# A change to a kernel

A Trainium2 kernel in raw Bass. Each change is traced through the code before it is run; then its result is given, and at the end why.

## The inputs

From the reference program:

~~~python
D_MODEL = 1024
BATCH = 1
SEQ = 1024
DEPTH = 1
HEAD_DIM = 64
N_HEADS_DIL = 8
N_HEADS_SB = 8
DIL_WIDTH = N_HEADS_DIL * HEAD_DIM
SB_WIDTH = N_HEADS_SB * HEAD_DIM
DIL_PATTERNS = ((128, 1), (512, 4), (2048, 16))
BLOCK = 128
ROPE_THETA = 500000.0
ROPE_DIM = HEAD_DIM // 4
N_MEM = 256
N_HEADS_MEM = 4
MEM_HEAD_DIM = 128
MEM_WIDTH = N_HEADS_MEM * MEM_HEAD_DIM
D_FF = -(-(8 * D_MODEL) // (3 * 256)) * 256
IN_COLS = 3 * DIL_WIDTH + 3 * SB_WIDTH + 2 * D_MODEL
RMS_EPS = 1e-6
MAX_POS_OFFSET = 1024
kernel_name = "hybrid_dilated_stickbreak_gated_block"
_drawn_inputs = setup_inputs
def setup_inputs(seed: int = 0) -> dict:
    key = jax.random.key(seed)
    ks = jax.random.split(key, 20)
    def w(k, shape):
        return jax.random.normal(k, shape, jnp.float32) * (shape[-2] ** -0.5)
    def gain(k, shape):
        return 1.0 + 0.01 * jax.random.normal(k, shape, jnp.float32)
    x = jax.random.normal(ks[0], (BATCH, SEQ, D_MODEL), jnp.float32)
    mem = jax.random.normal(ks[1], (BATCH, N_MEM, D_MODEL), jnp.float32)
    offs = jax.random.randint(ks[2], (BATCH, 1), 0, MAX_POS_OFFSET, dtype=jnp.int32)
    positions = offs + jnp.arange(SEQ, dtype=jnp.int32)[None, :]
    return {
        "x": x,
        "mem": mem,
        "positions": positions,
        "g_mix": gain(ks[3], (DEPTH, D_MODEL)),
        "w_in": w(ks[4], (DEPTH, D_MODEL, IN_COLS)),
        "w_up_a": w(ks[5], (DEPTH, DIL_WIDTH, D_MODEL)),
        "w_up_b": w(ks[6], (DEPTH, SB_WIDTH, D_MODEL)),
        "w_out": w(ks[7], (DEPTH, D_MODEL, D_MODEL)),
        "g_mem_q": gain(ks[8], (DEPTH, D_MODEL)),
        "g_mem_kv": gain(ks[9], (DEPTH, D_MODEL)),
        "w_q_mem": w(ks[10], (DEPTH, D_MODEL, MEM_WIDTH)),
        "w_kv_mem": w(ks[11], (DEPTH, D_MODEL, 2 * MEM_WIDTH)),
        "w_o_mem": w(ks[12], (DEPTH, MEM_WIDTH, D_MODEL)),
        "g_ffn": gain(ks[13], (DEPTH, D_MODEL)),
        "w_ffn_gate": w(ks[14], (DEPTH, D_MODEL, D_FF)),
        "w_ffn_up": w(ks[15], (DEPTH, D_MODEL, D_FF)),
        "w_ffn_down": w(ks[16], (DEPTH, D_FF, D_MODEL)),
        "g_final": gain(ks[17], (D_MODEL,)),
    }
def setup_inputs(seed=0):
    import zlib
    import numpy as np
    out = dict(_drawn_inputs(seed))
    spreads = {}
    factors = {'g_mix': 8.0, 'g_mem_q': 8.0, 'g_mem_kv': 8.0, 'g_ffn': 7.79, 'g_final': 5.751}
    for name, (base, spread) in spreads.items():
        noise = np.random.default_rng([zlib.crc32(name.encode()), seed]).standard_normal(out[name].shape)
        drawn = base * np.exp(spread * noise) if base else spread * noise
        out[name] = __import__('jax').numpy.asarray(drawn.astype(out[name].dtype))
    for name, factor in factors.items():
        out[name] = (out[name] * factor).astype(out[name].dtype)
    return out
~~~

## The kernel

This version passes the check below. Parts that the changes do not touch are left out, as marked.

~~~python
from contextlib import ExitStack
import concourse.bass as bass
from concourse import mybir
ALU = mybir.AluOpType
ACT = mybir.ActivationFunctionType
F32 = mybir.dt.float32
F32R = mybir.dt.float32r
I32 = mybir.dt.int32
AX_X = mybir.AxisListType.X
P = 128
T = 1024
D = 1024
KT = D // P
HALF = 512
NB = T // P
HD = 64
PAIRS = 4
NM = 256
# ... lines 19 to 31 left out
N_CHUNKS = len(CHUNKS)
N_A = N_CHUNKS // 2
LAG = 3
SLOTS = N_CHUNKS + LAG + 1
QUERIES = 2 * NB
def width(s):
    return CHUNKS[s][3] * P
def opens(s):
    _, b, c, n = CHUNKS[s]
    return c + n == b + 1
def closes(s):
    return 0 <= s < N_CHUNKS and CHUNKS[s][2] == 0
def query(s):
    return sum(closes(r) for r in range(s))
def siblings(s):
    return [s] if opens(s) else [s - 1, s]
class Plan:
    def __init__(self, names, passes, transposes):
        self.names = names
        self.units = {n: 2 * k for k, n in enumerate(names)}
        self.tile = {n: k for k, n in enumerate(names)}
        self.fill = [[] for _ in range(SLOTS)]
        self.end = {}
        self.turned = {}
        todo = [(n, half, p) for n in names for half in range(2) for p in range(3)]
        assert len(passes) == SLOTS and sum(passes) == len(todo)
        for s in range(SLOTS):
            for _ in range(passes[s]):
                n, half, p = todo.pop(0)
                self.fill[s].append((n, half, p))
# ... lines 62 to 68 stand in the diff
            self.after[engine][slot].append(what)
        for n in names:
            s = self.end[(n, 1)]
            if n in ("KB", "QB"):
                then("act", s + 2, "hi", n)
                then("dve", s + 3, "lo", n)
# ... lines 75 to 92 stand in the diff
SPLIT_NUMBER = {"KB": 3, "QB": 4, "QA": 5, "KA": 6, "TB": 3, "TA": 5}
HEAD_TILES = 3
HEAD_UNITS = 2 * HEAD_TILES
def blk(n, size=P):
    return slice(n * size, (n + 1) * size)
def build(nc, xT, memT, positions, gains, weights, ident_d, rope_d, bias_d, mask_d, outT):
    with ExitStack() as ctx:
        gates_d = nc.dram_tensor("gates_scratch", [2 * KT, P, T], F32, kind="Internal").ap()
        kv_d = nc.dram_tensor("memory_kv_scratch", [4, P, T], F32, kind="Internal").ap()
        o_d = nc.dram_tensor("o_scratch", [KT, P, T], F32, kind="Internal").ap()
# ... lines 103 to 109 left out
        n_hi = keep("n_hi", [P, KT, T], F32R)
        n_lo = keep("n_lo", [P, KT, T], F32R)
        rms = keep("rms", [P, T], F32)
        ident = keep("ident", [P, P], F32)
# ... lines 114 to 118 left out
        def phase(*tensors):
            with ExitStack() as p:
                return [p.enter_context(nc.sbuf_tensor(n, s, d)) for n, s, d in tensors]
        (x_f, sq0, pos_i, ang, rnd, mem_f, mem_r, mg_hi, mg_lo, mem_sq, k_f) = phase(
            ("x_f", [P, KT, T], F32), ("sq0", [P, 2, T], F32), ("pos_i", [P, T], I32), ("ang", [P, T], F32),
            ("rnd", [P, 2, T], F32), ("mem_f", [P, KT, NM], F32), ("mem_r", [P, NM], F32),
            ("mg_hi", [P, KT, NM], F32R), ("mg_lo", [P, KT, NM], F32R), ("mem_sq", [P, KT, NM], F32),
            ("k_f", [P, NM], F32))
        (_, vm_out, _, km_out) = phase(
            ("pad_x", [P, KT // 2, T], F32), ("vm_out", [P, 2, 2, MH * P], F32R),
# ... lines 129 to 142 stand in the diff
        (m_hi, m_lo, _, g_a, g_b, y_a, y_b) = phase(
            ("m_hi", [P, KT, T], F32R), ("m_lo", [P, KT, T], F32R), ("pad_g", [P, EARLY_H, T], F32),
            ("g_a", [P, 2, T], F32), ("g_b", [P, 2, T], F32),
            ("y_a", [P, 4, HALF], F32), ("y_b", [P, 2, HALF], F32))
        (_, h, sq, q_t) = phase(
            ("pad_m", [P, 2 * KT, T], F32), ("h", [P, KT, T], F32), ("sq", [P, T], F32), ("q_t", [P, T], F32))
        (qm_hi, qm_lo, km, vm, p_m, pm_hi, pm_lo) = phase(
            ("qm_hi", [P, MH, T], F32R), ("qm_lo", [P, MH, T], F32R),
            ("km", [P, 2, MH, NM], F32R), ("vm", [P, 2, 2, MH * P], F32R),
            ("p_m", [P, 3, 2, NM], F32), ("pm_hi", [P, 2, 2, 2 * P], F32R), ("pm_lo", [P, 2, 2, 2 * P], F32R))
        (a_hi, a_lo, g_f, u_f) = phase(
            ("a_hi", [P, 2, T], F32R), ("a_lo", [P, 2, T], F32R),
# ... lines 155 to 161 stand in the diff
        w_rounded, w_split, w_begun = sem("w_rounded"), sem("w_split"), sem("w_begun")
        bank_full, bank_free = sem("bank_full"), sem("bank_free")
        act_step, dve_step = sem("act_step"), sem("dve_step")
        squared, summed, mean_full, rms_raw, rms_ready = (
            sem("squared"), sem("summed"), sem("mean_full"), sem("rms_raw"), sem("rms_ready"))
        nhi_ready, nlo_ready = sem("nhi_ready"), sem("nlo_ready")
        ang_ready, sin_ready = sem("ang_ready"), sem("sin_ready")
        swap_in, rope_done = [sem("swap_q"), sem("swap_k")], sem("rope_done")
        qk_hi_s, qk_lo_s = sem("qk_hi"), sem("qk_lo")
        vt_full, vt_hi_s, vt_lo_s = sem("vt_full"), sem("vt_hi"), sem("vt_lo")
# ... lines 172 to 174 left out
        mask_ready, soft_ready, arg_ready = sem("mask_ready"), sem("soft_ready"), sem("arg_ready")
        pt_full, pt_hi_s, pt_lo_s, av_full = sem("pt_full"), sem("pt_hi_s"), sem("pt_lo_s"), sem("av_full")
        o_low_s, o_sum_s, o_out = sem("o_low_s"), sem("o_sum_s"), [sem(f"o_out{n}") for n in range(2)]
# ... lines 178 to 193 left out
        B_ROUND = B_MIX + HEAD_UNITS
        BANKS_ROUND = 2 * len(ROUND.names)
# ... lines 196 to 223 left out
        def _(sp):
# ... lines 225 to 232 left out
            sp.dma_start(ident[:], ident_d).then_inc(ident_in, 16)
            sp.dma_start(bias_A[:], bias_d).then_inc(bias_in, 16)
            sp.dma_start(mask_B[:], mask_d).then_inc(bias_in, 16)
# ... lines 236 to 241 left out
        def _(pool):
            def split(b, loaded, tile_free, number):
# ... lines 244 to 247 left out
                for part in range(2):
                    at = blk(part, HALF)
                    ins = pool.tensor_scalar(w_hi[:, b, at], stage[:, b, at], 1.0, 1.0, ALU.mult, ALU.mult)
                ins.then_inc(w_rounded, 1)
                pool.wait_ge(w_rounded, number)
                for part in range(4):
                    at = blk(part, 2 * P)
                    ins = pool.tensor_tensor(w_lo[:, b, at], stage[:, b, at], w_hi[:, b, at].bitcast(F32), ALU.subtract)
# ... lines 256 to 261 left out
            for c in range(2 * KT):
# ... lines 263 to 265 left out
                pool.tensor_tensor(part, part, sq[:, blk(c % 2, HALF)], ALU.add).then_inc(summed, 1)
        @block.tensor
        def _(pe):
            def passes(bank, units, mv_hi, mv_lo, which, ks, first, last, wait=None):
# ... lines 270 to 285 left out
            def begin_tile(number):
                pe.wait_ge(w_split, number)
            def product(bank, b, half, which=(0, 1, 2), hi=None, lo=None, wait=None):
                hi, lo = hi or n_hi, lo or n_lo
# ... lines 290 to 292 left out
            def mean(number, halves=range(2)):
                pe.wait_ge(summed, number)
# ... lines 295 to 340 left out
            def unit_pass(tile_number, buffer, half, p, banks_read):
                if p == 0:
                    if half == 0:
                        begin_tile(tile_number)
                    pe.wait_ge(bank_free, banks_read)
                lead, last = product(ps[:, half, :], buffer, half, (p,))
                if p == 0 and half == 0:
# ... lines 348 to 356 stand in the diff
                bank = i * BANKS_ROUND + B_ROUND
                def logits(s):
                    m, qb, c, _ = CHUNKS[s]
                    at = slice(c * P, c * P + width(s))
                    q_hi, q_lo, k_hi, k_lo = qk[m]
                    if s == 0:
# ... lines 363 to 369 stand in the diff
                    for n, (a, b) in enumerate(((q_hi, k_hi), (q_hi, k_lo), (q_lo, k_hi))):
                        for h in range(2):
                            hs = slice(h * HD, (h + 1) * HD)
                            ins = pe.matmul(ps[:, 2 + h, 0:width(s)], a[hs, blk(qb)], b[hs, at],
                                            start=(n == 0), stop=(n == 2 and not diagonal))
                    if diagonal:
                        for h in range(2):
                            ins = pe.matmul(ps[:, 2 + h, width(s) - P:width(s)], ident_r[:], mask_r[:],
                                            start=False, stop=True)
                    ins.then_inc(logits_full, 1)
                def transposes(s):
                    pe.wait_ge(p_ready, base + (s + 1))
                    if s:
                        pe.wait_ge(pt_lo_s, base + s)
                    for h in range(2):
                        for n in range(CHUNKS[s][3]):
                            ins = pe.transpose(ps_t[:, h, n, :], rows[:, s % 4, h, blk(n)], ident[:])
# ... lines 387 to 408 stand in the diff
                    if s < N_CHUNKS:
                        logits(s)
                    if 0 <= s - LAG - 1 < N_CHUNKS:
                        attend(s - LAG - 1)
                    if 0 <= s - LAG < N_CHUNKS:
                        transposes(s - LAG)
# ... lines 415 to 422 stand in the diff
                            unit_pass(i * TILES_IN + (tile + 1), tile % 2, half, p, bank + (unit - 1))
            for tile in range(3):
                for half in range(2):
                    for p in range(3):
                        unit_pass(W_MIX + tile + 1, tile % 2, half, p, B_MIX + max(0, 2 * tile + half - 1))
            pe.wait_ge(kv_lo_s, 2 * MH)
            for half in range(2):
# ... lines 430 to 436 stand in the diff
            pe.wait_ge(o_lo_s, KT // 2)
            pe.wait_ge(bank_free, B_GATED)
            with pe.Fori(0, KT // 2) as i:
                for b in range(2):
                    begin_tile(i * 2 + (W_GATED + b + 1))
                    for c in range(4):
# ... lines 443 to 446 left out
                        pe.wait_ge(bank_free, i * 8 + (B_GATED + n - 3))
                        lead, last = passes(
                            ps[:, n % 4, :], lambda k: (b, k * P), lambda k: n_hi[:, k, blk(half, HALF)],
                            lambda k: n_lo[:, k, blk(half, HALF)], (0, 1, 2), range(4 * m, 4 * m + 4), True, True)
# ... lines 451 to 453 left out
            with pe.Fori(0, KT // 2) as i:
                for b in range(2):
                    begin_tile(i * 2 + (W_OUT + b + 1))
                    for half in range(2):
                        n = 2 * b + half
                        pe.wait_ge(bank_free, i * 4 + (B_OUT + n - 3))
# ... lines 460 to 468 left out
            def q_pass(t, half, which, wait=None):
                p = which[0]
                if p == 0:
                    if half == 0:
                        begin_tile(W_QM + t + 1)
                    pe.wait_ge(bank_free, B_QM + 2 * t + half - (1 if t else 3))
# ... lines 475 to 483 left out
            pe.wait_ge(bank_free, B_QM)
# ... lines 485 to 523 left out
            pe.wait_ge(bank_free, B_OM)
            pe.wait_ge(om_lo, MU)
            with pe.Fori(0, KT // 4) as i:
                for b in range(2):
                    begin_tile(i * 2 + (W_OM + b + 1))
                    for c in range(4):
                        n = 4 * b + c
                        pe.wait_ge(bank_free, i * 8 + (B_OM + n - 3))
# ... lines 532 to 538 left out
            def wide(b, start, ring_at, wait=None):
                for half in range(2):
                    pe.wait_ge(bank_free, start + (half - 3))
# ... lines 542 to 548 left out
            def down(tile, buffer, start, ring_at):
                for n in range(KT):
# ... lines 551 to 553 left out
                    for half in range(2):
                        c = 2 * n + half
                        pe.wait_ge(bank_free, start + (c - 3))
# ... lines 557 to 586 left out
            for c in range(4):
                pe.wait_ge(bank_free, B_END + c - 3)
# ... lines 589 to 592 left out
            for c in range(2 * KT):
                if c < 4:
                    _, last = last_down(c, (1,), True)
                else:
                    if c == 4:
                        begin_tile(W_END + 2)
                    pe.wait_ge(bank_free, B_END + c - 3)
# ... lines 600 to 607 left out
        def _(act):
# ... lines 609 to 617 left out
            def factors(number):
                if number == 1:
                    act.wait_ge(bank_free, B_MIX)
                else:
                    act.wait_ge(rms_raw, number - 1)
                step(act.activation(rms[:], rms[:], ACT.Ln))
                act.activation(rms[:], rms[:], ACT.Exp, scale=-0.5).then_inc(rms_ready, 1)
            def kv_hi(t):
                if t < MH:
                    act.wait_ge(k_f_ready, t + 1)
                    act.activation(km_out[:, 0, t, :], k_f[:], ACT.Copy).then_inc(kv_hi_s, 1)
                else:
# ... lines 630 to 632 left out
                    act.activation(vm_out[:, 0, mt, blk(pair, NM)], ps[:, 2 + t % 6, 0:NM], ACT.Copy,
                                   scale=r_col[:, mt:mt + 1]).then_inc(kv_hi_s, 1)
# ... lines 635 to 640 left out
            for k in range(KT):
# ... lines 642 to 647 left out
                if k == 3:
                    act.wait_ge(mrms_raw, 1)
                    step(act.activation(mem_r[:], mem_r[:], ACT.Ln))
                    act.activation(mem_r[:], mem_r[:], ACT.Exp, scale=-0.5).then_inc(mrms, 1)
                if k in KEYS_AT:
                    kv_hi(KEYS_AT.index(k))
# ... lines 654 to 666 left out
                act.dma_start(kv_d[2 + a], vm_out[:, a, :, :].rearrange("p m n -> p (m n)").bitcast(F32)).then_inc(kv_out, 16)
            act.wait_ge(kv_out, 64)
            def swap_dma(n, src):
                for head in (0, HD):
                    for to, of in ((0, 8), (8, 0)):
                        act.dma_start(swap[head + to:head + to + 8, :], raw[head + of:head + of + 8, src, :]
                                      ).then_inc(swap_in[n], 16)
# ... lines 674 to 692 stand in the diff
                def row_of(s):
                    return rows[:, s % 4, :, 0:width(s)]
                def exponentials(s):
                    act.wait_ge(max_ready, i * NB + (query(s) + 1))
                    for kind, r in enumerate(siblings(s)):
                        for h in range(2):
                            row, c = rows[:, r % 4, h, 0:width(r)], query(s) % 2 * 2 + h
                            ins = act.activation(row, row, ACT.Exp, scale=HD ** -0.5, bias=stat[:, 1, c:c + 1],
                                                 accum_out=stat[:, 2 + kind, c:c + 1])
                    ins.then_inc(exp_ready, 1)
                def normalise(s):
                    act.wait_ge(inv_ready, i * NB + (query(s) + 1))
                    for r in siblings(s):
                        for h in range(2):
                            row, c = rows[:, r % 4, h, 0:width(r)], query(s) % 2 * 2 + h
                            ins = act.activation(row, row, ACT.Copy, scale=stat[:, 5, c:c + 1])
                        ins.then_inc(p_ready, 1)
                def scaled(s):
                    act.wait_ge(logits_full, base + (s + 1))
                    act.activation(row_of(s), ps[:, 2:4, 0:width(s)], ACT.Copy, scale=HD ** -0.5).then_inc(logits_free, 1)
                def softplus_rest(s):
                    e = e_row[:, s % 2, :, 0:width(s)]
                    n = i * (2 * N_A) + (STEPS_ACT + 2 * (s - N_A))
# ... lines 716 to 718 left out
                    act.activation(e, e, ACT.Exp, scale=-1.0).then_inc(act_step, 1)
                    act.wait_ge(act_step, n + 2)
                    act.activation(e, e, ACT.Ln, bias=1.0).then_inc(soft_ready, 1)
                def weights_of(s):
                    act.wait_ge(arg_ready, i * N_A + (s - N_A + 1))
                    act.activation(row_of(s), row_of(s), ACT.Exp).then_inc(p_ready, 1)
                for s in range(SLOTS + 2):
                    if N_A <= s < N_CHUNKS:
                        scaled(s)
                    u = s - LAG
                    if 0 <= u < N_CHUNKS:
                        n = CHUNKS[u][3]
                        act.wait_ge(pt_full, base + (u + 1))
                        act.activation(pt[:, :, 0:n, 0, :], ps_t[:, :, 0:n, :], ACT.Copy).then_inc(pt_hi_s, 1)
# ... lines 733 to 746 stand in the diff
                        softplus_rest(s)
                    for what, name, *rest in plan.after["act"][s]:
                        unit = plan.units.get(name)
                        if what == "swap":
                            act.wait_ge(bank_free, bank + (unit + 2))
                            if name == "KA":
                                act.wait_ge(rope_done, i * 2 + 3)
                            swap_dma(RAW[name], RAW[name])
                        elif what == "hi":
                            if name[1] == "A":
                                act.wait_ge(rope_done, i * 2 + (3 + RAW[name]))
                            else:
                                act.wait_ge(bank_free, bank + (unit + 2))
                            round_hi(name)
                        elif what == "store":
                            m = int(name[1])
                            act.wait_ge(bank_free, bank + (unit + 2))
                            act.dma_start(gates_d[bass.ds(i * 4 + m, 1), :, :].rearrange("o p n -> p (o n)"),
                                          raw[:, RAW[name], :]).then_inc(gate_out[m % 2], 16)
                    u = s - LAG - 2
                    if closes(u):
                        store_o(i, u)
                    if plan is LAST and s in LOAD_O:
                        act.wait_ge(bank_full, B_GATED)
                        for b in range(2):
                            act.wait_ge(o_out[b], 16 + 16 * (QUERIES // 2 * i + QUERIES // 4))
                        for k in LOAD_O[s]:
                            act.dma_start(n_lo[:, k, :].bitcast(F32), o_d[k]).then_inc(tile_in[k], 16)
                    if plan is LAST and s in ROUND_O:
                        round_o(ROUND_O[s])
            def round_o(k):
                act.wait_ge(tile_in[k], 32)
                act.activation(n_hi[:, k, :], n_lo[:, k, :].bitcast(F32), ACT.Copy).then_inc(o_hi_s, 1)
            def store_o(i, s):
                m, qb, _, _ = CHUNKS[s]
                u = query(s)
                act.wait_ge(o_sum_s, i * QUERIES + (u + 1))
                dst = o_d[bass.ds(i + 4 * "AB".index(m), 1), :, blk(qb)].rearrange("o (h d) q -> d (o h) q", h=2)
                act.dma_start(dst, o_sum[:, u % 2, :, :]).then_inc(o_out[u % 2], 16)
            STEPS_ACT = steps[0]
            act.wait_ge(bias_in, 32)
# ... lines 788 to 793 stand in the diff
            steps[0] += PAIRS * 2 * N_A
            def load_gates(j, b):
                for g, at in ((g_a, 0), (g_b, KT)):
                    act.dma_start(g[:, b, :], gates_d[bass.ds(j + at, 1), :, :].rearrange("o p n -> p (o n)")
                                  ).then_inc(g_in[b], 16)
            for b in range(2):
                act.wait_ge(o_out[b], PAIRS * QUERIES // 2 * 16 + 16)
# ... lines 801 to 810 left out
            def gated(i, more):
                for b in range(2):
# ... lines 813 to 815 left out
                    for half in range(2):
                        act.wait_ge(y_ready, i * 4 + (2 * b + half + 1))
                        apart(act)
                        act.activation(m_hi[:, bass.ds(i * 2 + b, 1), blk(half, HALF)].rearrange("p o n -> p (o n)"),
                                       y_a[:, 2 * b + half, :], ACT.Copy).then_inc(m_hi_s, 1)
# ... lines 821 to 830 left out
            def next_operand(j, number, g, banks):
                act.wait_ge(bank_free, banks)
# ... lines 833 to 836 left out
                act.activation(nj, hj, ACT.Copy, scale=gj).then_inc(nhi_ready, 1)
                act.wait_ge(summed, number + (KT + 1))
# ... lines 839 to 848 left out
            def q_round(t):
                act.wait_ge(bank_free, B_QM + 2 * t + 2)
                act.activation(qm_hi[:, t, :], q_t[:], ACT.Copy).then_inc(qm_hi_s, 1)
            q_round(0)
            for s in range(MU + 4):
                if s < MU:
                    act.wait_ge(mx_ready, s + 1)
                    for j in range(2):
                        c = 2 * (s % 2) + j
                        ins = act.activation(p_m[:, s % 3, j, :], ps[:, 2 + s % 2, blk(j, NM)], ACT.Exp,
                                             scale=P ** -0.5, bias=stat[:, 1, c:c + 1], accum_out=stat[:, 2, c:c + 1])
# ... lines 860 to 868 left out
                if 0 <= u < MU:
                    hd, qp = divmod(u, HU)
                    act.wait_ge(mav_full, u + 1)
                    act.activation(qm_hi[:, hd, blk(qp, 2 * P)], ps[:, 6 + u % 2, 0:2 * P], ACT.Copy).then_inc(om_hi, 1)
# ... lines 873 to 879 left out
            def hidden(f, gate_out_of_psum, number):
                act.wait_ge(bank_free, gate_out_of_psum)
                act.activation(g_f[:, f, :], g_f[:, f, :], ACT.Silu).then_inc(silu_ready, 1)
                act.wait_ge(hidden_ready, number)
                act.activation(a_hi[:, f, :], u_f[:, f, :], ACT.Copy).then_inc(a_hi_s, 1)
# ... lines 885 to 890 left out
            def last_factors(half):
# ... lines 892 to 894 left out
                act.activation(part, part, ACT.Exp, scale=-0.5).then_inc(rms_ready, 1)
            def store(half, k):
                act.wait_ge(out_ready, half * KT + k + 1)
                act.dma_start(outT[k][:, blk(half, HALF)], h[:, k, blk(half, HALF)]).then_inc(out_done, 16)
            for c in range(2 * KT):
                half, j = divmod(c, KT)
                act.wait_ge(bank_free, B_END + c + 1)
                if c >= 2:
                    act.wait_ge(summed, 3 * KT + c)
                act.activation(sq[:, blk(c % 2, HALF)], h[:, j, blk(half, HALF)], ACT.Square).then_inc(squared, 1)
# ... lines 905 to 913 left out
        def _(dve):
# ... lines 915 to 921 left out
            def raw_factors(number):
                dve.wait_ge(mean_full, 2 * number - 2)
                dve.tensor_scalar(rms[:], flat(ps[:, 6:8, :]), EPS, None, ALU.add).then_inc(rms_raw, 1)
# ... lines 925 to 928 left out
            for k in range(KT):
                dve.wait_ge(mg_hi_s, k + 1)
                dve.scalar_tensor_tensor(mg_lo[:, k, :], mem_f[:, k, :], gain[:, G_MEMKV + k:G_MEMKV + k + 1],
                                         mg_hi[:, k, :].bitcast(F32), ALU.mult, ALU.subtract).then_inc(mg_lo_s, 1)
# ... lines 933 to 942 left out
            def kv_lo(t):
                bank = ps[:, 2 + t % 6, 0:NM]
                if t < MH:
# ... lines 946 to 950 left out
                    dve.tensor_tensor(k_f[:], bank, mem_r[:], ALU.mult).then_inc(k_f_ready, 1)
# ... lines 952 to 961 left out
            for k in range(KT):
                dve.wait_ge(nhi_ready, k + 1)
                dve.scalar_tensor_tensor(n_lo[:, k, :], x_f[:, k, :], gain[:, G_MIX + k:G_MIX + k + 1],
                                         n_hi[:, k, :].bitcast(F32), ALU.mult, ALU.subtract).then_inc(nlo_ready, 1)
# ... lines 966 to 968 left out
                dve.tensor_tensor(rms[:], rms[:], sq0[:, k % 2, :], ALU.add).then_inc(summed, 1)
                if k == 2:
                    dve.wait_ge(mmean, 1)
                    dve.tensor_scalar(mem_r[:], ps[:, 7, 0:NM], EPS, None, ALU.add).then_inc(mrms_raw, 1)
# ... lines 973 to 982 left out
            dve.tensor_scalar(rnd[:, 1, :], rnd[:, 1, :], -1.0, pi / 2, ALU.mult, ALU.add).then_inc(ang_ready, 1)
# ... lines 984 to 986 left out
            for half in range(2):
                dve.tensor_scalar(rms[:, blk(half, HALF)], ps[:, half, :], EPS, None, ALU.add).then_inc(bank_free, 1)
            dve.wait_ge(sin_ready, 2)
            step(dve.memset(swap[:], 0.0))
            for b in range(2):
                dve.memset(o_sum[:, b, :, :], 0.0).then_inc(o_out[b], 16)
            for b in range(2):
                dve.memset(raw[:, b, 0:1], 0.0).then_inc(gate_out[b], 16)
# ... lines 995 to 997 left out
            def read_out(name, half, bank_unit):
                dve.wait_ge(bank_full, bank_unit + 1)
                dve.tensor_tensor(raw[:, RAW[name], blk(half, HALF)], ps[:, half, :], rms[:, blk(half, HALF)],
                                  ALU.mult).then_inc(bank_free, 1)
            def lo_part(name, number, filled):
                dst, hi = qk[name[1]][1 if name[0] == "Q" else 3], qk[name[1]][0 if name[0] == "Q" else 2]
                dve.wait_ge(bank_free, filled)
                dve.wait_ge(qk_hi_s, number)
                dve.tensor_tensor(dst[:], raw[:, RAW[name], :], hi[:].bitcast(F32), ALU.subtract).then_inc(qk_lo_s, 1)
            def rope(src, swapped, follow, parts=range(3)):
                x = raw[:, src, :]
                if 0 in parts:
                    dve.wait_ge(swap_in[src], swapped)
                    follow(dve.tensor_tensor(swap[:], swap[:], sin_t[:], ALU.mult))
                if 1 in parts:
# ... lines 1013 to 1025 stand in the diff
            rope(0, 64, step)
            read_out("KA", 1, B_MIX + 3)
            lo_part("QA", 1, B_MIX + 2)
            read_out("VA", 0, B_MIX + 4)
            rope(1, 64, step)
# ... lines 1031 to 1037 stand in the diff
                                  ALU.subtract).then_inc(o_lo_s, 1)
            def round_(i, plan, links):
                base = i * N_CHUNKS
                bank = i * BANKS_ROUND + B_ROUND
                local = [0]
                def link(ins):
                    local[0] += 1
                    ins.then_inc(dve_step, 1)
                    dve.wait_ge(dve_step, i * LINKS + (steps[0] + local[0]))
                def biased(s):
                    _, qb, c, _ = CHUNKS[s]
                    at = T - (qb + 1) * P + c * P
                    dve.wait_ge(logits_full, base + (s + 1))
                    if not opens(s):
                        dve.wait_ge(logits_free, base + s)
                    for h in range(2):
                        u = query(s) % 2 * 2 + h
                        top = stat[:, 0, u:u + 1]
                        apart(dve)
                        ins = dve.tensor_tensor_reduce(
                            out=rows[:, s % 4, h, 0:width(s)], in0=ps[:, 2 + h, 0:width(s)],
                            in1=bias_A[:, at:at + width(s)], scale=1.0,
                            scalar=NEG_MAX if opens(s) else top, op0=ALU.add, op1=ALU.max, accum_out=top)
                    ins.then_inc(logits_free, 1)
                    if closes(s):
# ... lines 1063 to 1066 left out
                def inverses(s):
                    u = query(s) % 2 * 2
                    dve.wait_ge(exp_ready, i * NB + (query(s) + 1))
# ... lines 1070 to 1074 left out
                def remaining(s):
                    w = width(s)
                    row, e = rows[:, s % 4, :, 0:w], e_row[:, s % 2, :, 0:w]
                    dve.wait_ge(soft_ready, i * N_A + (s - N_A + 1))
# ... lines 1079 to 1083 left out
                    link(ins)
                    if not closes(s):
                        link(dve.tensor_copy(stat[:, 6, 0:2], e[:, :, 0]))
                def argument(s):
                    w = width(s)
                    row = rows[:, s % 4, :, 0:w]
                    dve.tensor_tensor(row, row, e_row[:, s % 2, :, 0:w], ALU.subtract).then_inc(arg_ready, 1)
                for s in range(SLOTS + 2):
                    if s < N_A:
                        biased(s)
                    if N_A <= s - 1 < N_CHUNKS:
                        remaining(s - 1)
                    u = s - LAG
                    if 0 <= u < N_CHUNKS:
                        n = CHUNKS[u][3]
                        dve.wait_ge(pt_hi_s, base + (u + 1))
                        dve.tensor_tensor(pt[:, :, 0:n, 1, :], ps_t[:, :, 0:n, :], pt[:, :, 0:n, 0, :].bitcast(F32),
                                          ALU.subtract).then_inc(pt_lo_s, 1)
                    if N_A <= s - 1 < N_CHUNKS:
                        argument(s - 1)
                    if closes(s - 1) and s - 1 < N_A:
                        inverses(s - 1)
                    u = s - LAG - 1
                    if closes(u):
# ... lines 1108 to 1119 stand in the diff
                            rope(RAW[name], i * 64 + 128, link, rest)
                        elif what == "lo":
                            lo_part(name, i * 4 + SPLIT_NUMBER[name], bank + (unit + 2))
                        elif what == "read":
                            split = {"KB": 1, "QB": 2, "QA": 3, "KA": 4, "G0": 5 if plan is ROUND else 3,
                                     "G1": 6 if plan is ROUND else 4}.get(name)
                            stored = {"KB": 1, "QB": 1, "G2": 2, "G3": 2}.get(name)
# ... lines 1127 to 1130 left out
                            read_out(name, rest[0], bank + (unit + rest[0]))
                    if plan is LAST and s - 1 in ROUND_O:
                        o_rest(ROUND_O[s - 1])
                assert local[0] == links
            LINKS = 4 + 2 * N_A + 4 + QUERIES + 4
            dve.wait_ge(bias_in, 32)
            with dve.Fori(0, PAIRS - 1) as i:
                round_(i, ROUND, LINKS)
            round_(PAIRS - 1, LAST, LINKS - 4)
# ... lines 1140 to 1144 left out
            with dve.Fori(0, KT // 2) as i:
                for b in range(2):
                    j = i * 2 + b
                    dve.wait_ge(g_ready, i * 4 + (2 * b + 2))
                    for c in range(4):
# ... lines 1150 to 1153 left out
                        dve.tensor_tensor((ya, yb)[m], ps[:, n % 4, :], (g_a, g_b)[m][:, b, blk(half, HALF)], ALU.mult
                                          ).then_inc(bank_free, 1)
                        if m == 0:
                            continue
                        dve.wait_ge(bank_free, i * 8 + (B_GATED + n + 1))
                        dve.tensor_tensor(ya, ya, yb, ALU.add).then_inc(y_ready, 1)
                        dve.wait_ge(m_hi_s, i * 4 + (2 * b + half + 1))
                        hi = flat(m_hi[:, bass.ds(j, 1), blk(half, HALF)])
                        lo = flat(m_lo[:, bass.ds(j, 1), blk(half, HALF)])
                        dve.tensor_tensor(lo, ya, hi.bitcast(F32), ALU.subtract).then_inc(m_lo_s, 1)
            def add_product(j, bank, start):
                for half in range(2):
# ... lines 1166 to 1168 left out
                    dve.tensor_tensor(hj, ps[:, bank + half, :], hj, ALU.add).then_inc(bank_free, 1)
            def next_operand(j, number, g, start):
                dve.wait_ge(bank_free, start + 2)
                dve.wait_ge(nhi_ready, number + (KT + 1))
                gj = gain[:, bass.ds(j + g, 1)]
                dve.scalar_tensor_tensor(column(n_lo, j), column(h, j), gj, column(n_hi, j).bitcast(F32),
                                         ALU.mult, ALU.subtract).then_inc(nlo_ready, 1)
                dve.wait_ge(squared, number + (KT + 1))
                dve.wait_ge(summed, number + (KT + 1))
                dve.tensor_tensor(rms[:], rms[:], sq[:], ALU.add).then_inc(summed, 1)
# ... lines 1179 to 1194 left out
            def q_read(t, half):
# ... lines 1196 to 1199 left out
                dve.tensor_tensor(q_t[:, blk(half, HALF)], ps[:, half, :], rms[:, blk(half, HALF)], ALU.mult
                                  ).then_inc(bank_free, 1)
            def q_split(t):
                dve.wait_ge(bank_free, B_QM + 2 * t + 2)
                dve.wait_ge(qm_hi_s, t + 1)
                dve.tensor_tensor(qm_lo[:, t, :], q_t[:], qm_hi[:, t, :].bitcast(F32), ALU.subtract).then_inc(qm_lo_s, 1)
# ... lines 1206 to 1208 left out
            for s in range(MU + 4):
# ... lines 1210 to 1228 left out
                if 0 <= u < MU:
                    dve.wait_ge(mt_hi, u + 1)
                    dve.tensor_tensor(pm_lo[:, u % 2, :, :], ps[:, 4 + u % 2, :].rearrange("p (m n) -> p m n", m=2),
                                      pm_hi[:, u % 2, :, :].bitcast(F32), ALU.subtract).then_inc(mt_lo, 1)
                u = s - 3
                if 0 <= u < MU:
                    hd, qp = divmod(u, HU)
                    dve.wait_ge(om_hi, u + 1)
                    dve.tensor_tensor(qm_lo[:, hd, blk(qp, 2 * P)], ps[:, 6 + u % 2, 0:2 * P],
                                      qm_hi[:, hd, blk(qp, 2 * P)].bitcast(F32), ALU.subtract).then_inc(om_lo, 1)
# ... lines 1239 to 1250 left out
            def half_out(dst, unit, bank):
                for half in range(2):
                    dve.wait_ge(bank_full, unit + (half + 1))
                    dve.tensor_tensor(dst[:, blk(half, HALF)], ps[:, bank + half, :], rms[:, blk(half, HALF)],
                                      ALU.mult).then_inc(bank_free, 1)
            def hidden(f, unit, bank, number):
                half_out(u_f[:, f, :], unit, bank)
                dve.wait_ge(bank_free, unit + 2)
                dve.wait_ge(silu_ready, number)
                dve.tensor_tensor(u_f[:, f, :], u_f[:, f, :], g_f[:, f, :], ALU.mult).then_inc(hidden_ready, 1)
                dve.wait_ge(a_hi_s, number)
# ... lines 1262 to 1275 left out
            def last_add(c):
# ... lines 1277 to 1279 left out
                dve.tensor_tensor(hj, ps[:, c % 4, :], hj, ALU.add).then_inc(bank_free, 1)
            def last_raw(half):
                dve.wait_ge(mean_full, 5 + half)
                dve.tensor_scalar(rms[:, blk(half, HALF)], ps[:, 6 + half, :], EPS, None, ALU.add).then_inc(rms_raw, 1)
# ... lines 1284 to 1299 left out
def weight_stream(np, w_in, w_up_a, w_up_b, w_out, w_q_mem, w_kv_mem, w_o_mem, w_ffn_gate, w_ffn_up, w_ffn_down):
# ... lines 1301 to 1320 left out
    def down(pair):
        rows = w_ffn_down[pair * 2 * P:(pair + 1) * 2 * P]
# ... lines 1323 to 1328 left out
def constants(np):
    ident = np.eye(P, dtype=np.float32)
# ... lines 1331 to 1342 left out
def kernel(**inputs):
# ... lines 1344 to 1349 left out
    ident, rope, bias, mask = constants(np)
# ... lines 1351 to 1366 left out
~~~

## The check

Each version is built for the chip and then run in the instruction-level simulator with its race detector on. The run must end, and the outputs must be finite and agree with the reference within bounds. A version can fail by a data race, a semaphore race, a deadlock, NaN or inf, wrong values, a read of memory that it has not written, or a refusal by the build. The simulator fills memory that was never written with NaN and refuses most reads of bytes that still belong to an earlier tile.

## Change 1, to the kernel above

~~~diff
--- before.py
+++ after.py
@@ -62,7 +62,7 @@
                 self.end[(n, half)] = s
             for n, at in transposes.items():
                 if s in at:
-                    self.fill[s].insert(1, (n, at.index(s), None))
+                    self.fill[s].insert(0, (n, at.index(s), None))
                     self.turned[s] = (n, at.index(s))
         self.after = {"dve": [[] for _ in range(SLOTS + 2)], "act": [[] for _ in range(SLOTS + 2)]}
         def then(engine, slot, *what):
@@ -75,18 +75,19 @@
             elif n in ("QA", "KA"):
                 then("act", s + 2, "swap", n)
                 then("dve", s + 3, "rope", n, 0, 1, 2)
-                then("act", s + 4, "hi", n)
-                then("dve", s + 5, "lo", n)
+                free = N_A + (n == "KA") + 1
+                then("act", max(s + 4, free), "hi", n)
+                then("dve", max(s + 5, free + 1), "lo", n)
             elif n[0] == "G":
                 then("act", min(s + 2, SLOTS), "store", n)
         for (n, half), s in self.end.items():
             then("dve", s + 1, "read", n, half)
         for work in self.after["dve"]:
             work.sort(key=lambda w: w[0] == "rope")
-ROUND = Plan(("VB", "KB", "QB", "QA", "KA", "VA", "G0", "G1", "G2", "G3"),
-             [2] * 12 + [3] * 8 + [2] * 4 + [1] * 4, {"TB": (4, 5), "TA": (17, 19)})
-LAST = Plan(("VB", "KB", "QB", "G0", "G1", "G2", "G3"),
-            [2] * 21 + [0] * 7, {"TB": (4, 5)})
+ROUND = Plan(("KB", "QB", "QA", "KA", "VB", "VA", "G0", "G1", "G2", "G3"),
+             [3] * 6 + [2] * 6 + [3, 2] * 5 + [1] * 5 + [0], {"TB": (12, 14), "TA": (18, 20)})
+LAST = Plan(("KB", "QB", "VB", "G0", "G1", "G2", "G3"),
+            [2] * 21 + [0] * 7, {"TB": (10, 12)})
 LOAD_O = {max(LAST.end.values()) + 2 + n: [k for k in (2 * n, 2 * n + 1) if k < KT - 1] for n in range(4)}
 ROUND_O = {min(LOAD_O) + 3 + k: k for k in range(4)}
 RAW = {"QA": 0, "KA": 1, "VA": 2, "KB": 0, "QB": 1, "VB": 2, "G0": 0, "G1": 1, "G2": 0, "G3": 1}
@@ -129,14 +130,14 @@
             ("pad_k", [P, KT, T], F32), ("km_out", [P, 2, MH, NM], F32R))
         (sin_t, cos_t, qkA_q_hi, qkA_q_lo, qkA_k_hi, qkA_k_lo, qkB_q_hi, qkB_q_lo, qkB_k_hi,
          qkB_k_lo, vA, vB, pt, rows, e_row, mask_r, ident_r, _, raw, swap, bias_A, mask_B,
-         o_low, o_sum) = phase(
+         zero_r, o_low, o_sum) = phase(
             ("sin_m", [P, T], F32), ("cos_m", [P, T], F32),
             *[(f"qk{n}", [P, T], F32R) for n in range(8)],
             ("vA", [P, NB, 2, 2, HD], F32R), ("vB", [P, NB, 2, 2, HD], F32R),
             ("pt", [P, 2, 4, 2, P], F32R),
-            ("rows", [P, 4, 2, HALF], F32), ("e_row", [P, 2, 2, HALF], F32), ("mask_r", [P, P], F32R), ("ident_r", [P, P], F32R), ("pad_r", [P, T // 2 - 2 * P], F32),
+            ("rows", [P, 4, 2, HALF], F32), ("e_row", [P, 2, 2, HALF], F32), ("mask_r", [P, P], F32R), ("ident_r", [P, P], F32R), ("pad_r", [P, P], F32),
             ("raw", [P, 3, T], F32), ("swap", [P, T], F32),
-            ("bias_A", [P, T], F32), ("mask_B", [P, P], F32),
+            ("bias_A", [P, T], F32), ("mask_B", [P, P], F32), ("zero_r", [P, P], F32R),
             ("o_low", [HD, 2, 2, P], F32), ("o_sum", [HD, 2, 2, P], F32))
         qk = {"A": (qkA_q_hi, qkA_q_lo, qkA_k_hi, qkA_k_lo), "B": (qkB_q_hi, qkB_q_lo, qkB_k_hi, qkB_k_lo)}
         v_of = {"A": vA, "B": vB}
@@ -155,7 +156,7 @@
             ("g_f", [P, 2, T], F32), ("u_f", [P, 2, T], F32))
         ps = ctx.enter_context(nc.psum_tensor("ps", [P, 8, HALF], F32))
         ps_t = ps[:, 4:6, :].rearrange("p h (n q) -> p h n q", q=P)
-        ps_v = ps[:, 6:8, 2 * P:4 * P].rearrange("p b (n q) -> p b n q", q=P)
+        ps_o = ps[:, 6:8, :].rearrange("p b (h a q) -> p b h a q", h=2, a=2)
         const_in, ident_in, bias_in, pos_in = sem("const_in"), sem("ident_in"), sem("bias_in"), sem("pos_in")
         tile_in = [sem(f"tile{k}_in") for k in range(KT)]
         w_in_s = [sem("w_stage0_in"), sem("w_stage1_in")]
@@ -348,9 +349,9 @@
                     lead.then_inc(w_begun, 1)
                 if p == 2:
                     last.then_inc(bank_full, 1)
-            def v_transposes(half):
+            def v_transposes(half, b):
                 for n in range(4):
-                    ins = pe.transpose(ps_v[:, n // 2, n % 2, :], raw[:, 2, blk(half * 4 + n)], ident[:])
+                    ins = pe.transpose(ps[:, b, blk(n)], raw[:, 2, blk(half * 4 + n)], ident[:])
                 ins.then_inc(vt_full, 1)
             def round_(i, plan):
                 base = i * N_CHUNKS
@@ -363,7 +364,7 @@
                         pe.wait_ge(qk_lo_s, i * 4 + 2)
                     if s == N_A:
                         pe.wait_ge(qk_lo_s, i * 4 + 4)
-                        pe.wait_ge(mask_ready, 2)
+                        pe.wait_ge(mask_ready, 3)
                     if s:
                         pe.wait_ge(logits_free, base + s)
                     diagonal = m == "B" and opens(s)
@@ -387,22 +388,29 @@
                     ins.then_inc(pt_full, 1)
                 def attend(s):
                     m, _, c, n = CHUNKS[s]
-                    turned = plan.turned.get(s + LAG)
+                    turned = plan.turned.get(s + LAG - 1) if opens(s) else None
                     if turned:
                         pe.wait_ge(vt_lo_s, i * 4 + (SPLIT_NUMBER[turned[0]] + turned[1]))
                     if s == 0:
                         pe.wait_ge(vt_lo_s, i * 4 + 2)
+                        pe.wait_ge(mask_ready, 3)
                     if s == N_A:
                         pe.wait_ge(vt_lo_s, i * 4 + 4)
                     pe.wait_ge(pt_lo_s, base + (s + 1))
-                    if opens(s) and s:
-                        pe.wait_ge(o_sum_s, i * QUERIES + query(s))
-                    for kb in range(n):
-                        for h in range(2):
-                            ins = pe.matmul(ps[:, 6 + h, 0:2 * P],
+                    if opens(s) and query(s) >= 2:
+                        pe.wait_ge(o_sum_s, i * QUERIES + (query(s) - 1))
+                    alone = opens(s) and closes(s)
+                    r = 6 + query(s) % 2
+                    if opens(s) and not alone:
+                        pe.matmul(ps[:, r, :], zero_r[:], pt[:, 0, 0:2, :, :].rearrange("p n a q -> p (n a q)"),
+                                  start=True, stop=False)
+                    for h in range(2):
+                        for kb in range(n):
+                            ins = pe.matmul(ps[:, r, blk(h, 2 * P)],
                                             v_of[m][:, c + kb, h, :, :].rearrange("p a d -> p (a d)"),
                                             pt[:, h, kb, :, :].rearrange("p a q -> p (a q)"),
-                                            start=(opens(s) and kb == 0), stop=(closes(s) and kb == n - 1))
+                                            start=(alone and kb == 0),
+                                            stop=(closes(s) and kb == n - 1 and (alone or h == 1)))
                     if closes(s):
                         ins.then_inc(av_full, 1)
                 for s in range(SLOTS):
@@ -415,8 +423,9 @@
                     for name, half, p in plan.fill[s]:
                         if p is None:
                             pe.wait_ge(bank_free, bank + (plan.units["V" + name[1]] + 2))
-                            pe.wait_ge(o_sum_s, i * QUERIES + (query(s - LAG - 1) + 1))
-                            v_transposes(half)
+                            q = query(s - LAG - 1)
+                            pe.wait_ge(o_sum_s, i * QUERIES + q)
+                            v_transposes(half, 6 + (q + 1) % 2)
                         else:
                             unit = plan.units[name] + half
                             tile = W_MIX + HEAD_TILES + plan.tile[name]
@@ -430,7 +439,7 @@
                 if half:
                     pe.wait_ge(vt_lo_s, half)
                 pe.wait_ge(bank_free, B_MIX + 6)
-                v_transposes(half)
+                v_transposes(half, 5)
             with pe.Fori(0, PAIRS - 1) as i:
                 round_(i, ROUND)
             round_(PAIRS - 1, LAST)
@@ -674,19 +683,17 @@
             def round_hi(name):
                 m, which = name[1], name[0]
                 act.activation(qk[m][0 if which == "Q" else 2][:], raw[:, RAW[name], :], ACT.Copy).then_inc(qk_hi_s, 1)
-            def v_hi(m, half, number):
+            def v_hi(m, half, number, b):
                 act.wait_ge(vt_full, number)
-                for b in range(2):
-                    ins = act.activation(v_of[m][:, blk(2 * half + b, 2), :, 0, :],
-                                         ps_v[:, b, :, :].rearrange("p n (h d) -> p n h d", h=2), ACT.Copy)
-                ins.then_inc(vt_hi_s, 1)
+                act.activation(v_of[m][:, blk(half, 4), :, 0, :],
+                               ps[:, b, :].rearrange("p (n h d) -> p n h d", n=4, h=2), ACT.Copy).then_inc(vt_hi_s, 1)
             for n, name in enumerate(("QA", "KA")):
                 act.wait_ge(bank_free, B_MIX + 2 * n + 2)
                 swap_dma(n, n)
                 act.wait_ge(rope_done, n + 1)
                 round_hi(name)
             for half in range(2):
-                v_hi("A", half, half + 1)
+                v_hi("A", half, half + 1, 5)
             def round_(i, plan):
                 base = i * N_CHUNKS
                 bank = i * BANKS_ROUND + B_ROUND
@@ -733,14 +740,14 @@
                     u = s - LAG - 1
                     if closes(u):
                         act.wait_ge(av_full, i * QUERIES + (query(u) + 1))
-                        act.activation(o_low[:, query(u) % 2, :, :], ps[HD:P, 6:8, 0:P], ACT.Copy).then_inc(o_low_s, 1)
+                        act.activation(o_low[:, query(u) % 2, :, :], ps_o[HD:P, query(u) % 2, :, 0, :], ACT.Copy).then_inc(o_low_s, 1)
                     if N_A <= s - 2 < N_CHUNKS:
                         weights_of(s - 2)
                     if closes(s - 1) and s - 1 < N_A:
                         normalise(s - 1)
                     if s in plan.turned:
                         name, half = plan.turned[s]
-                        v_hi(name[1], half, i * 4 + (SPLIT_NUMBER[name] + half))
+                        v_hi(name[1], half, i * 4 + (SPLIT_NUMBER[name] + half), 6 + (query(s - LAG - 1) + 1) % 2)
                     if closes(s) and s < N_A:
                         exponentials(s)
                     if N_A <= s < N_CHUNKS:
@@ -788,6 +795,7 @@
             act.wait_ge(ident_in, 16)
             act.activation(mask_r[:], mask_B[:], ACT.Copy).then_inc(mask_ready, 1)
             act.activation(ident_r[:], ident[:], ACT.Copy).then_inc(mask_ready, 1)
+            act.activation(zero_r[:], ident[:], ACT.Copy, scale=0.0).then_inc(mask_ready, 1)
             with act.Fori(0, PAIRS - 1) as i:
                 round_(i, ROUND)
             round_(PAIRS - 1, LAST)
@@ -1013,13 +1021,11 @@
                     follow(dve.tensor_tensor(x, x, cos_t[:], ALU.mult))
                 if 2 in parts:
                     dve.tensor_tensor(x, x, swap[:], ALU.add).then_inc(rope_done, 1)
-            def v_lo(m, half, number):
+            def v_lo(m, half, number, b):
+                v = v_of[m][:, blk(half, 4), :, :, :]
                 dve.wait_ge(vt_hi_s, number)
-                for b in range(2):
-                    v = v_of[m][:, blk(2 * half + b, 2), :, :, :]
-                    ins = dve.tensor_tensor(v[:, :, :, 1, :], ps_v[:, b, :, :].rearrange("p n (h d) -> p n h d", h=2),
-                                            v[:, :, :, 0, :].bitcast(F32), ALU.subtract)
-                ins.then_inc(vt_lo_s, 1)
+                dve.tensor_tensor(v[:, :, :, 1, :], ps[:, b, :].rearrange("p (n h d) -> p n h d", n=4, h=2),
+                                  v[:, :, :, 0, :].bitcast(F32), ALU.subtract).then_inc(vt_lo_s, 1)
             read_out("QA", 0, B_MIX)
             read_out("QA", 1, B_MIX + 1)
             read_out("KA", 0, B_MIX + 2)
@@ -1031,7 +1037,7 @@
             read_out("VA", 1, B_MIX + 5)
             lo_part("KA", 2, B_MIX + 4)
             for half in range(2):
-                v_lo("A", half, half + 1)
+                v_lo("A", half, half + 1, 5)
             def o_rest(k):
                 dve.wait_ge(o_hi_s, k + 1)
                 dve.tensor_tensor(n_lo[:, k, :], n_lo[:, k, :].bitcast(F32), n_hi[:, k, :].bitcast(F32),
@@ -1108,12 +1114,12 @@
                         r = query(u) % 2
                         o = o_low[:, r, :, :]
                         dve.wait_ge(o_low_s, i * QUERIES + (query(u) + 1))
-                        link(dve.tensor_tensor(o, ps[0:HD, 6:8, 0:P], o, ALU.add))
+                        link(dve.tensor_tensor(o, ps_o[0:HD, r, :, 0, :], o, ALU.add))
                         dve.wait_ge(o_out[r], i * (QUERIES // 2 * 16) + (query(u) // 2 + 1) * 16)
-                        dve.tensor_tensor(o_sum[:, r, :, :], o, ps[0:HD, 6:8, P:2 * P], ALU.add).then_inc(o_sum_s, 1)
+                        dve.tensor_tensor(o_sum[:, r, :, :], o, ps_o[0:HD, r, :, 1, :], ALU.add).then_inc(o_sum_s, 1)
                     if s in plan.turned:
                         name, half = plan.turned[s]
-                        v_lo(name[1], half, i * 4 + (SPLIT_NUMBER[name] + half))
+                        v_lo(name[1], half, i * 4 + (SPLIT_NUMBER[name] + half), 6 + (query(s - LAG - 1) + 1) % 2)
                     for what, name, *rest in plan.after["dve"][s]:
                         unit = plan.units.get(name)
                         if what == "rope":
~~~

### Trace

1. Hunks in order.
- `fill[s].insert(0, ...)`: transposes go first in a slot's fill.
- `then` for QA and KA: `hi` and `lo` are held to at least slot N_A+1 or N_A+2 and after.
- ROUND and LAST: new name order, TB at (12, 14) and (10, 12); ROUND also has new passes and TA at (18, 20).
- `zero_r` is new, and `pad_r` shrinks from 256 to 128 columns.
- `ps_v` goes; `ps_o` is banks 6 and 7 viewed as [b, h, a, q].
- `v_transposes`, `v_hi` and `v_lo` take a bank; bank 5 in the head, `6 + (q + 1) % 2` in rounds.
- `mask_ready` is awaited at 3, with a third increment added.
- `attend`: one bank per query, a zero matmul as opener, `o_sum_s` wait one query looser.
- ACT and DVE read outs go through `ps_o`.

2. Slot arithmetic. The constants at lines 19 to 31 are left out. The pass lists have 28 entries (6+6+10+5+1), and `SLOTS = N_CHUNKS + LAG + 1`, so N_CHUNKS = 24 and N_A = 12. The sum is 18+12+25+5 = 60 = 10 names × 6 passes. The LAST list sums to 42 = 7 × 6. The assert holds for both.

3. Where each ROUND unit ends. Slots 0 to 5 take 18 passes: KB ends at 0 and 1, QB at 2 and 3, QA at 4 and 5. Slots 6 to 11 take 2 each: KA half 0 ends at 7 and half 1 at 8, then VB half 0 ends at 10 and half 1 at 11. VA ends at 12 and 14. The gates end at 15/16, 17/18, 20/21 and 23/26.

4. Split order. ACT `hi` falls at KB 3, QB 5, QA max(9, 13) = 13, KA max(12, 14) = 14; DVE `lo` at 4, 6, 14, 15. That is the order of `SPLIT_NUMBER` 3, 4, 5, 6. QA's `hi` overwrites the A query tensor at slot 13, and ACT's `scaled(12)` at slot 12 has already waited `logits_full` at base+13, so A's logits are finished. QA is read into raw 0 at slots 5 and 6, after KB's `lo` at slot 4, which itself waits for KB's `hi`. Nothing collides here.

5. Rope and swap. QA swaps on ACT at slot 7 and ropes on DVE at slot 8. KA swaps at slot 10 behind `rope_done, i * 2 + 3` and ropes at 11. The order is consistent.

6. New operands. `zero_r` is float32r of ident times 0.0, written by ACT before the round loop, and PE waits `mask_ready` 3 at `s == 0`. The zero matmul writes 512 fp32 columns, exactly one bank, with start set, so later matmuls without start accumulate in both heads' halves. When a query is `alone`, the second head's start clears bits but not data, as the Trainium skill's PSUM page states, and the first head's group is already complete. The moving operand `pt[:, 0, 0:2]` could hold unwritten bytes if the first opener had n = 1; the chunk list is left out, so this stays open.

7. Layout. Removing 128 columns of pad and adding 128 of `zero_r` keeps the total, but `raw`, `swap`, `bias_A` and `mask_B` start 512 bytes lower. If every phase starts at the same base, as `phase` suggests, `raw` now begins 89.5 KiB in, while `k_f` spans 89 to 90 KiB. The first writes of `raw` are on DVE after the `kv_lo` work in its program; part of that region is left out, so no fault is shown.

8. TB's place in ROUND: can the transposes at slot 12 get their input? PE's fill at slot 12 begins with `pe.wait_ge(bank_free, bank + (plan.units["V" + name[1]] + 2))`. VB is the fifth name, so its unit is 8 and the target is bank+10. In a round, `bank_free` rises by `read_out` only: KB gives 1 and 2, QB 3 and 4, QA 5 and 6, KA 7 and 8, VB 9 and 10. The tenth increment is the read of VB half 1. By `then("dve", s + 1, "read", n, half)` with end 11, that read sits in DVE slot 12.

9. What DVE does in slot 12 before that read. The code has `if s in plan.turned:` with `v_lo(...)` first, and only then `for what, name, *rest in plan.after["dve"][s]:`. So `v_lo("B", 0, 3, ...)` comes first, with `dve.wait_ge(vt_hi_s, number)`, number = 3 for i = 0. The head gave `vt_hi_s` only 2. The third increment is ACT's `v_hi` at slot 12, which opens with `act.wait_ge(vt_full, number)` at 3. `vt_full` rises only in `v_transposes`, and the third one is exactly the PE instruction group of step 8.

10. The ring is closed. PE waits for DVE's read of VB half 1; DVE waits in `v_lo` ahead of that read; ACT waits for PE. Could another instruction break it? PE issued VB half 1's third pass in slot 11, so `bank_full` is there, but DVE cannot pass its own wait, since each engine has one program counter. Moving the transposes to index 0 does not matter: any position in slot 12's fill comes before PE's later slots, and no pass in slot 12 increments `bank_free`. The wait numbers scale with i, but the first trip already stops.

11. The other plans, for comparison. LAST: VB ends at slot 8, is read at 9 and turned at 10; there is a slot in between. TA in ROUND: VA ends at 14, is read at 15 and turned at 18. The earlier ROUND had VB ending at 2, read at 3, turned at 4. Only TB half 0 in the new ROUND has read and turn in the same slot.

12. Bank choice for the turns. At slot 12 the bank is the one opposite to `query(8)`, with queries below it summed by `o_sum_s`. The guard on its next use is `turned.get(s + LAG - 1)` at an opener, which fits if the next query opens at s = 10. Chunk order is left out, so it is not settled; it would be met later than slot 12 in any case.

13. Head bank 5. PE waits `vt_lo_s, half` between the halves, and `transposes(0)` into banks 4 and 5 waits `p_ready`, which follows DVE's `inverses`, later in DVE's program than the head's `v_lo`. The reuse is ordered.

14. Weighing. The ring of steps 8 to 10 rests on printed lines and holds on every schedule in round 0, slot 12. The open points (the opener's `pt` bytes, the chunk order, the shifted `raw`) are only possible. The forecast is a hang of PE, ACT and DVE.

Verdict before the run: it deadlocks (chance of passing: 3 in 100).

### Result

The version deadlocked.

~~~text
DeadlockException: Deadlock detected!
simulate(): machine quiescent with 10 timeline(s) still parked — deadlock:
  Core 0: PE waits for DVE, DVE waits for ACT, ACT waits for PE.
  The program has branches, so an instruction said to be still to come may never run.
  Core 0: PE is stuck at I-1161 (RegisterAlu, just before kernel.py:354): bank_free (Sem118) is 17 and must be >= 18. DVE I-6319 (TensorTensor, kernel.py:1008) adds 1 on each pass of its loop, and DVE is stuck in that loop at I-6609; 113 more instructions would add to it.
  Core 0: DVE is stuck at I-6609 (TensorTensor, kernel.py:1027): vt_hi (Sem136) is 2 and must be >= 3. ACT I-4814 (Activation, kernel.py:688) would add 1, but ACT is stuck at it; 5 more instructions would add to it.
  Core 0: ACT is stuck at I-4814 (Activation, kernel.py:688): vt_full (Sem135) is 2 and must be >= 3. PE I-1166 (Matmult, kernel.py:354) would add 1, but comes 4 instructions after I-1161, where PE is stuck; 5 more instructions would add to it.
  Core 0: SP is stuck at I-8316 (FusedRegOps, just before kernel.py:241): w_split (Sem115) is 17 and must be >= 18. PL I-131 (
~~~

## Trying a fix

Steps 8 to 10 found this ring: PE's `bank_free` 17 of 18, DVE's `vt_hi` 2 of 3 and ACT's `vt_full` 2 of 3. The message is cut at PL. VB must finish by slot 10; keeping TB at (12, 14) preserves `attend`'s opener guards.

~~~diff
--- before.py
+++ after.py
@@ -86,5 +86,5 @@
             work.sort(key=lambda w: w[0] == "rope")
 ROUND = Plan(("KB", "QB", "QA", "KA", "VB", "VA", "G0", "G1", "G2", "G3"),
-             [3] * 6 + [2] * 6 + [3, 2] * 5 + [1] * 5 + [0], {"TB": (12, 14), "TA": (18, 20)})
+             [3] * 8 + [2] * 3 + [0] + [3, 2] * 5 + [1] * 5 + [0], {"TB": (12, 14), "TA": (18, 20)})
 LAST = Plan(("KB", "QB", "VB", "G0", "G1", "G2", "G3"),
             [2] * 21 + [0] * 7, {"TB": (10, 12)})
~~~

The list keeps 28 entries and sum 60. KA now ends at 6 and 7, VB at 9 and 10, so DVE reads VB half 1 in slot 11, before slot 12's `v_lo`. KA swaps at 9 and ropes at 10, still after QA's rope. Later slots are unchanged. The left-out chunk order and waits may hide a race over the turned banks or the shifted `raw`; a pass remains likelier. Chance of passing: 73 in 100.

The patched version passed the check.

The pass confirms that finishing VB one slot earlier opens the ring, and no later fault showed in the simulator; the patched version was not run on a chip. It cures the fault and adds no wait, but leaves slot 11 without a weight pass. "VB must finish by slot 10" holds while `v_lo` stays ahead of the reads in DVE's slot and TB's slots and wait stay as printed.

## Why change 1 failed

The deciding rule is that a wait blocks all later instructions of its engine. PE's wait for `bank_free` before the transposes also stands in the passing kernel, where VB ended in slot 2, was read in slot 3 and turned in slot 4; there the read came before `v_lo` in DVE's program. A chip would hang as well (not run): the Trainium skill's page on debugging hangs names unsatisfiable semaphore waits as a cause.

The trace in hindsight. The forecast was right, by the cause the message reports. Steps 8 to 10 decided it and hold: the target bank+10, the tenth read behind `v_lo` in DVE's slot 12, and the closed ring. Steps 6, 7 and 12 left doubts on left-out lines: the opener's `pt` bytes, the shifted `raw`, and the chunk order behind the turn banks. The patched version keeps all three and passes, so in the simulator none of them is a fault. That pass settles nothing about the chip.

To carry over. When a schedule table moves a producer or a consumer, find the slot of each engine's instruction and its place within that slot. A wait deadlocks if an increment that it still needs sits behind an instruction that cannot go on until the waiter does.
